# A change to a kernel

A Trainium2 kernel in Tile. Each change is traced through the code before it is run; then its result is given, and at the end why.

## The inputs

From the reference program:

~~~python
D_MODEL = 1024
BATCH = 1
SEQ = 1024
DEPTH = 1
CHUNK = 64
BAND_CHUNKS = 9
ATTN_HEADS = 8
HEAD_DIM = 64
ATTN_WIDTH = ATTN_HEADS * HEAD_DIM
POOL_WINDOWS = (2, 4, 8, 16)
POOL_GROUPS = len(POOL_WINDOWS)
POOL_WIDTH = D_MODEL // 2
POOL_GROUP_DIM = POOL_WIDTH // POOL_GROUPS
MAX_REL_DIST = 256
N_REL = 2 * MAX_REL_DIST + 1
D_FF = 2816
CONV_WIDTH = 3
N_BRANCH = 2
IN_WIDTH = 3 * ATTN_WIDTH + POOL_WIDTH + N_BRANCH * D_MODEL
EPS = 1e-6
kernel_name = "hybrid_chunk_attn_pool_sandwich"
_drawn_inputs = setup_inputs
def setup_inputs(seed: int = 0) -> dict:
    key = jax.random.key(seed)
    ks = jax.random.split(key, 20)
    f32 = jnp.float32
    def nrm(k, shape, s):
        return jax.random.normal(k, shape, f32) * s
    return {
        "x": jax.random.normal(ks[0], (BATCH, SEQ, D_MODEL), f32),
        "norm_mix_pre": 1.0 + nrm(ks[1], (DEPTH, D_MODEL), 0.05),
        "w_in": nrm(ks[2], (DEPTH, D_MODEL, IN_WIDTH), D_MODEL ** -0.5),
        "b_gate": nrm(ks[3], (DEPTH, N_BRANCH * D_MODEL), 0.01),
        "rel_bias": nrm(ks[4], (DEPTH, ATTN_HEADS, N_REL), 0.1),
        "w_attn_out": nrm(ks[5], (DEPTH, ATTN_WIDTH, D_MODEL), ATTN_WIDTH ** -0.5),
        "w_pool_group": nrm(ks[6], (DEPTH, POOL_GROUPS, POOL_GROUP_DIM, POOL_GROUP_DIM), POOL_GROUP_DIM ** -0.5),
        "pool_scale": 1.0 + nrm(ks[7], (DEPTH, POOL_WIDTH), 0.1),
        "w_pool_out": nrm(ks[8], (DEPTH, POOL_WIDTH, D_MODEL), POOL_WIDTH ** -0.5),
        "w_o": nrm(ks[9], (DEPTH, D_MODEL, D_MODEL), D_MODEL ** -0.5),
        "norm_mix_post": 1.0 + nrm(ks[10], (DEPTH, D_MODEL), 0.05),
        "norm_ffn_pre": 1.0 + nrm(ks[11], (DEPTH, D_MODEL), 0.05),
        "w_up": nrm(ks[12], (DEPTH, D_MODEL, 2 * D_FF), D_MODEL ** -0.5),
        "conv_w": nrm(ks[13], (DEPTH, CONV_WIDTH, 2 * D_FF), CONV_WIDTH ** -0.5),
        "conv_b": nrm(ks[14], (DEPTH, 2 * D_FF), 0.01),
        "w_down": nrm(ks[15], (DEPTH, D_FF, D_MODEL), D_FF ** -0.5),
        "norm_ffn_post": 1.0 + nrm(ks[16], (DEPTH, D_MODEL), 0.05),
    }
def setup_inputs(seed=0):
    import zlib
    import numpy as np
    out = dict(_drawn_inputs(seed))
    spreads = {}
    factors = {'b_gate': 8.0, 'rel_bias': 6.42, 'conv_b': 7.049}
    for name, (base, spread) in spreads.items():
        noise = np.random.default_rng([zlib.crc32(name.encode()), seed]).standard_normal(out[name].shape)
        drawn = base * np.exp(spread * noise) if base else spread * noise
        out[name] = __import__('jax').numpy.asarray(drawn.astype(out[name].dtype))
    for name, factor in factors.items():
        out[name] = (out[name] * factor).astype(out[name].dtype)
    return out
~~~

## The kernel

This version passes the check below. Parts that the changes do not touch are left out, as marked.

~~~python
from contextlib import ExitStack
import numpy as np
import concourse.bass as bass
import concourse.tile as tile
from concourse import mybir
from concourse._compat import with_exitstack
from concourse.masks import make_identity
F32 = mybir.dt.float32
F32R = mybir.dt.float32r
AF = mybir.ActivationFunctionType
ALU = mybir.AluOpType
PSUM = bass.MemoryType.PSUM
DRAM = bass.MemoryType.DRAM
P = 128
S = 1024
D = 1024
H = 8
DH = 64
DFF = 2816
NG = DFF // P
POOL_WINDOWS = (2, 4, 8, 16)
EPS = 1e-6
C_GPRE = 0
C_BGATE = 8
C_PSCALE = 24
C_CB = 28
C_CW = 72
C_INV = 204
NCOL = 220
IN_PAIRS = (
# ... lines 31 to 36 left out
def trunk(ctx, tc, xq, xn, w_in, cols, bias, w_ao, w_pg, w_po, w_o, gpost, w_up, w_dn, out):
    nc = tc.nc
    A, V, G = nc.scalar, nc.vector, nc.gpsimd
    def pool(st, name, bufs, **kw):
        if kw.get("space") is not DRAM:
            kw["reuse_waits"] = "tile"
        return st.enter_context(tc.tile_pool(name=name, bufs=bufs, **kw))
    const = pool(ctx, "const", 1)
    rawp = pool(ctx, "rawp", 6)
    wsp = pool(ctx, "wsp", 4)
    dram = ctx.enter_context(tc.tile_pool(name="dram", bufs=1, space=DRAM))
    q_d = dram.tile([4, 2, P, S], F32, name="q_d")
    k_d = dram.tile([4, 2, P, S], F32, name="k_d")
    v_d = dram.tile([4, 2, P, 1024], F32, name="v_d")
    u_d = dram.tile([4, P, S], F32, name="u_d")
    sig_d = dram.tile([16, P, S], F32, name="sig_d")
    mx_d = dram.tile([4, 2, P, S], F32, name="mx_d")
    tb_d = dram.tile([8, P, S], F32, name="tb_d")
    x1_d = dram.tile([8, P, D], F32, name="x1_d")
    g_d = dram.tile([NG, 2, P, S], F32, name="g_d")
    cv = const.tile([P, NCOL], F32, name="cv")
    ident = const.tile([P, P], F32, name="ident")
    def raw_tile(name):
        return rawp.tile([P, 2048], F32, tag="raw", name=name)
    def split(hi, lo, src, eng=None):
        A.copy(hi, src)
        (eng or V).tensor_tensor(lo, src, hi.bitcast(F32), ALU.subtract)
    def mm3(ps, wh, wl, xh, xl, start, stop):
        n = len(wh)
        for i in range(n):
            for p, (a, b) in enumerate(((wh, xh), (wh, xl), (wl, xh))):
                nc.tensor.matmul(
                    ps, a[i], b[i],
                    start=start and i == 0 and p == 0,
                    stop=stop and i == n - 1 and p == 2,
                    skip_group_check=True,
                )
    def split_w(src, name, eng=None):
        wh = wsp.tile([P, 4, P], F32R, tag="wh", name=f"wh_{name}")
        wl = wsp.tile([P, 4, P], F32R, tag="wl", name=f"wl_{name}")
        split(wh, wl, src, eng)
        return wh, wl
    def half_product(raw, X, psp, name, t, evict):
        w = raw.rearrange("p (f q k c) -> p f q k c", f=2, q=2, k=4)
        acc = [psp.tile([P, 512], F32, tag="XY"[t], name=f"{name}_{f}{t}") for f in range(2)]
        for i in range(2):
            for f in range(2):
                wh, wl = split_w(w[:, f, i], f"{name}_{t}{i}{f}")
                th, tl = X[i, t]
                mm3(acc[f], [wh[:, k] for k in range(4)], [wl[:, k] for k in range(4)],
                    [th[:, k] for k in range(4)], [tl[:, k] for k in range(4)], i == 0, i == 1)
        for f in range(2):
            evict(f, t, acc[f], None)
    def operands(tp, q):
        T, X = {}, {}
        def sp(name, src, tag=None):
            tag = tag or name
            hi = tp.tile([P, 4, 512], F32R, tag=f"{tag}h", name=f"{name}h")
            lo = tp.tile([P, 4, 512], F32R, tag=f"{tag}l", name=f"{name}l")
            for c in range(2):
                split(hi[:, 2 * c:2 * c + 2], lo[:, 2 * c:2 * c + 2], src[:, 2 * c:2 * c + 2])
            T[name] = (hi, lo)
            return hi, lo
        def sub(o, a, b, eng):
            for c in range(2):
                s = slice(2 * c, 2 * c + 2)
                eng.tensor_tensor(o[:, s], a[:, s], b[:, s], ALU.subtract)
        b11, b12, b21, b22 = q[0, 0], q[0, 1], q[1, 0], q[1, 1]
        def quadrant(i, j):
            X[i, j] = sp(f"B{i + 1}{j + 1}", q[i, j], "T4" if (i, j) == (0, 1) else None)
        def rest():
            sub(b11, b12, b11, V)
            sp("T1", b11)
            sub(b12, b22, b12, V)
            sub(b11, b22, b11, V)
            sp("T2", b11)
            sp("T3", b12)
            sub(b21, b21, b11, V)
            sp("T4", b21)
            return T
        return X, quadrant, rest
    def strassen(raw, T, psp, tmp, name, evict):
        w = raw.rearrange("p (f q k c) -> p f q k c", f=2, q=2, k=4)
        w11, w12, w21, w22 = w[:, 0, 0], w[:, 0, 1], w[:, 1, 0], w[:, 1, 1]
        def st(n):
            return tmp.tile([P, 4, P], F32, tag="S", name=f"{n}_{name}", bufs=4)
        def pt(n):
            return tmp.tile([P, 512], F32, tag="pp", name=f"{n}_{name}", bufs=6)
        s1, s2, s3, s4 = st("s1"), st("s2"), st("s3"), st("s4")
        G.tensor_tensor(s1, w21, w22, ALU.add)
        G.tensor_tensor(s2, s1, w11, ALU.subtract)
        G.tensor_tensor(s4, w12, s2, ALU.subtract)
        G.tensor_tensor(s3, w11, w21, ALU.subtract)
        X = psp.tile([P, 512], F32, tag="X", name=f"X_{name}")
        Y = psp.tile([P, 512], F32, tag="Y", name=f"Y_{name}")
        Z = psp.tile([P, 512], F32, tag="Z", name=f"Z_{name}")
        def prod(ps, wsrc, tn, start, n):
            wh, wl = split_w(wsrc, f"{n}_{name}")
            th, tl = T[tn]
            mm3(ps, [wh[:, i] for i in range(4)], [wl[:, i] for i in range(4)],
                [th[:, i] for i in range(4)], [tl[:, i] for i in range(4)], start, True)
        p1, p5, u2 = pt("p1"), pt("p5"), pt("u2")
        prod(X, w11, "B11", True, "1")
        A.copy(p1, X)
        prod(Y, s1, "T1", True, "5")
        A.copy(p5, Y)
        prod(X, s2, "T2", False, "6")
        A.copy(u2, X)
        prod(Y, s4, "B22", False, "3")
        evict(0, 1, Y, u2)
        prod(X, s3, "T3", False, "7")
        evict(1, 1, X, p5)
        prod(Z, w12, "B21", True, "2")
        evict(0, 0, Z, p1)
        prod(X, w22, "T4", False, "4")
        evict(1, 0, X, None)
    def rstd_of(r, ssq, tmp, n):
        v = tmp.tile([P, n], F32, tag="rs_v", name="rs_v")
        s = tmp.tile([P, n], F32, tag="rs_s", name="rs_s")
        a = tmp.tile([P, n], F32, tag="rs_a", name="rs_a")
        V.tensor_scalar(v, ssq, 1.0 / D, EPS, ALU.mult, ALU.add)
        A.activation(s, v, AF.Sqrt)
        V.reciprocal(r, s)
        if n == 1:
            V.scalar_tensor_tensor(a, r, r, v, ALU.mult, ALU.mult)
        else:
            V.tensor_tensor(a, r, r, ALU.mult)
            V.tensor_tensor(a, a, v, ALU.mult)
        V.tensor_scalar(a, a, -0.5, 1.5, ALU.mult, ALU.add)
        V.tensor_tensor(r, r, a, ALU.mult)
    with ExitStack() as ph:
        Tp = pool(ph, "Tp1", 1)
        tmp = pool(ph, "tmp1", 2)
        psp = pool(ph, "ps1", 2, space=PSUM)
        raws = {}
        def load_win(pi):
            raws[pi] = raw_tile(f"win{pi}")
            nc.sync.dma_start(raws[pi], w_in[pi])
        q = {}
        nc.sync.dma_start(cv, cols)
        for ij in ((0, 0), (0, 1), (1, 0), (1, 1)):
            t = raw_tile("xq")
            q[ij] = t.rearrange("p (k n) -> p k n", k=4)
            nc.sync.dma_start(t, xq[ij[0], ij[1]])
            if ij == (0, 0):
                load_win(0)
        load_win(1)
        make_identity(nc, ident)
        ones = const.tile([P, 1], F32, name="ones")
        G.memset(ones, 1.0)
        zeros = const.tile([P, 8], F32, name="zeros")
        G.memset(zeros, 0.0)
        def half_tile(name):
            return tmp.tile([P, 512], F32, tag="pp", bufs=6, name=name)
        def out_tile(f, dt=F32):
            return tmp.tile([P, 512], dt, tag="hl", bufs=4, name=f)
        ssq = psp.tile([P, 512], F32, tag="m", name="ssq")
        nc.tensor.matmul(ssq[:, 0:8], ident, zeros, start=True, stop=False, skip_group_check=True)
        X, quadrant, rest = operands(Tp, q)
        for i, j in ((0, 0), (0, 1), (1, 0), (1, 1)):
            t = q[i, j]
            for k in range(4):
                sq = half_tile("sq")
                A.activation(sq, t[:, k], AF.Square)
                for b in range(4):
                    nc.tensor.matmul(ssq[:, 4 * j + b:4 * j + b + 1], sq[:, b * P:(b + 1) * P], ones,
                                     start=False, stop=i == 1 and j == 1 and k == 3 and b == 3,
                                     skip_group_check=True)
                c = C_GPRE + 4 * i + k
                V.tensor_scalar(t[:, k], t[:, k], cv[:, c:c + 1], None, ALU.mult)
            quadrant(i, j)
        r8 = tmp.tile([P, 8], F32, tag="r8", name="r8")
        rstd_of(r8, ssq[:, 0:8], tmp, 8)
        rstd_b = tmp.tile([P, S], F32, tag="rstd_b", name="rstd_b", bufs=1)
        for j in range(2):
            rb = half_tile("rb").rearrange("p (b c) -> p b c", b=4)
            V.tensor_copy(rb, r8[:, 4 * j:4 * j + 4].unsqueeze(2).to_broadcast([P, 4, P]))
            rps = psp.tile([P, 512], F32, tag="m", name="rps")
            for b in range(4):
                nc.tensor.matmul(rps[:, b * P:(b + 1) * P], rb[:, b], ident, start=True, stop=True)
            A.copy(rstd_b[:, 512 * j:512 * j + 512], rps)
        def store_split(hd, ld, src):
            hi, lo = out_tile("hi", F32R), out_tile("lo", F32R)
            split(hi, lo, src)
            nc.sync.dma_start(hd, hi.bitcast(F32))
            nc.sync.dma_start(ld, lo.bitcast(F32))
        def evict_in(fb):
            def evict(f, t, ps, add):
                b = fb[f]
                s = slice(512 * t, 512 * t + 512)
                d = half_tile(f"d{b}_{t}")
                src = ps
                if add is not None:
                    V.tensor_tensor(d, ps, add, ALU.add)
                    src = d
                if b < 4:
                    V.scalar_tensor_tensor(d, src, DH ** -0.5, rstd_b[:, s], ALU.mult, ALU.mult)
                    store_split(q_d[b, 0][:, s], q_d[b, 1][:, s], d)
                    return
                V.tensor_tensor(d, src, rstd_b[:, s], ALU.mult)
                if b < 8:
                    store_split(k_d[b - 4, 0][:, s], k_d[b - 4, 1][:, s], d)
                elif b < 12:
                    pv = psp.tile([P, 512], F32, tag="m", name="vps")
                    for i in range(4):
                        nc.tensor.transpose(pv[:, i * P:(i + 1) * P], d[:, i * P:(i + 1) * P], ident)
                    pv = pv.rearrange("p (k h d) -> p k h d", k=4, h=2)
                    vt = tmp.tile([P, 4, 2, 2, DH], F32R, tag="o", bufs=3, name="vt")
                    split(vt[:, :, :, 0, :], vt[:, :, :, 1, :], pv)
                    nc.sync.dma_start(v_d[b - 8, t], vt.bitcast(F32).rearrange("p k h a d -> p (k h a d)"))
                elif b < 16:
                    nc.sync.dma_start(u_d[b - 12][:, s], d)
                else:
                    c = C_BGATE + b - 16
                    A.activation(d, d, AF.Sigmoid, bias=cv[:, c:c + 1])
                    nc.sync.dma_start(sig_d[b - 16][:, s], d)
            return evict
        def pooled_load(m):
            u = tmp.tile([P, S], F32, tag="o", name=f"u{m}", bufs=3)
            nc.sync.dma_start(u, u_d[m])
            return u
        def pooled_path(m, u):
            w = POOL_WINDOWS[m]
            src = u
            step = 1
            while step < w:
                dst = tmp.tile([P, S], F32, tag="o", bufs=3, name=f"pl{m}_{step}")
                V.tensor_copy(dst[:, :step], src[:, :step])
                V.tensor_tensor(dst[:, step:], src[:, step:], src[:, :S - step], ALU.add)
                src = dst
                step *= 2
            e = w - 1
            V.tensor_tensor(src[:, :e], src[:, :e], cv[:, C_INV:C_INV + e], ALU.mult)
            V.tensor_tensor(src[:, :e], src[:, :e], u[:, :e], ALU.subtract)
            V.scalar_tensor_tensor(src[:, e:], src[:, e:], 1.0 / w, u[:, e:], ALU.mult, ALU.subtract)
            wg = tmp.tile([P, P], F32, tag="S", bufs=4, name=f"wg{m}")
            nc.sync.dma_start(wg, w_pg[m])
            wgh = wsp.tile([P, P], F32R, tag="wh", name=f"wgh{m}")
            wgl = wsp.tile([P, P], F32R, tag="wl", name=f"wgl{m}")
            split(wgh, wgl, wg)
            for j in range(2):
                s = slice(512 * j, 512 * j + 512)
                ph_ = wsp.tile([P, 512], F32R, tag="wh", name=f"pdh{m}")
                pl_ = wsp.tile([P, 512], F32R, tag="wl", name=f"pdl{m}")
                split(ph_, pl_, src[:, s])
                ps = psp.tile([P, 512], F32, tag="m", name=f"mxp{m}")
                mm3(ps, [wgh], [wgl], [ph_], [pl_], True, True)
                mo = half_tile(f"mo{m}")
                A.activation(mo, ps, AF.Identity, scale=cv[:, C_PSCALE + m:C_PSCALE + m + 1])
                store_split(mx_d[m, 0][:, s], mx_d[m, 1][:, s], mo)
        for pi, fb in enumerate(IN_PAIRS):
            for n in (pi + 1, pi + 2):
                if n < len(IN_PAIRS) and n not in raws and pi >= 1:
                    load_win(n)
            u = pooled_load(pi - 7) if 7 <= pi < 11 else None
            if pi == 0:
                ev = evict_in(fb)
                for t in range(2):
                    half_product(raws[0], X, psp, "i0", t, ev)
                T = rest()
            else:
                strassen(raws[pi], T, psp, tmp, f"i{pi}", evict_in(fb))
            if u is not None:
                pooled_path(pi - 7, u)
    atp = ExitStack()
    ap_ = pool(atp, "atp", 1, side="right")
    ath = ap_.tile([P, 4, S], F32R, name="ath")
    atl = ap_.tile([P, 4, S], F32R, name="atl")
    sgp = pool(atp, "sgp", 2, side="right")
    def load_block(wsrc, m, name):
        wr = sgp.tile([P, 4, P], F32, tag="wr", name=f"wr_{name}{m}")
        nc.sync.dma_start(wr, wsrc[m])
        return wr
    def out_block(wr, m, xh, xl, ps_tile, name, eng=None):
        wh, wl = split_w(wr, f"{name}{m}", eng)
        r = []
        for j in range(2):
            ps = ps_tile()
            s = slice(512 * j, 512 * j + 512)
            mm3(ps, [wh[:, i] for i in range(4)], [wl[:, i] for i in range(4)],
                [xh[:, i, s] for i in range(4)], [xl[:, i, s] for i in range(4)], True, True)
            r.append((s, ps))
        return r
    with ExitStack() as ph:
# ... lines 321 to 324 left out
        mxh = atn.tile([P, 4, S], F32R, name="mxh", bufs=1)
        mxl = atn.tile([P, 4, S], F32R, name="mxl", bufs=1)
        PT = []
        for i in range(2):
            pth = atn.tile([P, 6, 256], F32R, name=f"pth{i}", bufs=1)
            ptl = atn.tile([P, 6, 256], F32R, name=f"ptl{i}", bufs=1)
# ... lines 331 to 334 left out
        def yb_tile():
            return psf.tile([P, 512], F32, tag="yb", name="ybp")
        vvs, heads, ybs = {}, {}, {}
        def load_pair(m):
            vv = rawp.tile([P, 8, 2, 2, DH], F32R, tag="raw", name=f"vv{m}")
            nc.sync.dma_start(vv.bitcast(F32).rearrange("p (t k) h a d -> p t (k h a d)", t=2),
                              v_d[m].rearrange("t p n -> p t n"))
            vvs[m] = vv
        def load_head(h):
            m, e = h // 2, h % 2
            r = slice(e * 64, e * 64 + 64)
            qs = atn.tile([P, S], F32R, tag="qs", name=f"qs{h}")
            kh = atn.tile([P, S], F32R, tag="kh", name=f"kh{h}")
            kl = atn.tile([P, S], F32R, tag="kl", name=f"kl{h}")
# ... lines 349 to 353 left out
            bt = atn.tile([P, 640], F32, tag="bt", name=f"bt{h}")
# ... lines 355 to 358 left out
        def load_yb(m):
            sg = sgp.tile([P, S], F32, tag="sg", name=f"sgb{m}")
            nc.sync.dma_start(sg, sig_d[8 + m])
            ybs[m] = sg, load_block(w_po, m, "yb")
        def head(h):
# ... lines 364 to 366 left out
            for J in range(4):
                pth, ptl = PT[J % 2]
                pes = []
                for a in range(2):
# ... lines 371 to 373 left out
                    pst = psS.tile([P, 1024], F32, tag="s", name="pst")
# ... lines 375 to 390 left out
                    sm = atn.tile([P, 640], F32, tag="sm", name="sm", bufs=3)
                    so = sm.rearrange("p (c n) -> p c n", c=2) if n == 640 else sm[:, :n]
                    st = atn.tile([P, 4], F32, tag="st", name="st", bufs=4)
                    V.tensor_tensor_reduce(so, sv, bv, -1.0, 3e38, ALU.add, ALU.min, st[:, 0:1])
                    pe = atn.tile([P, 640], F32, tag="pe", name="pe", bufs=4)
# ... lines 396 to 409 left out
                for runs in banks:
                    tp = psT.tile([P, 512], F32, tag="t", name="tp")
# ... lines 412 to 425 left out
                if J % 2 == 0:
                    f = psf.tile([P, 512], F32, tag="f", name="f")
# ... lines 428 to 439 left out
                sm2 = atn.tile([P, 512], F32, tag="sm2", name="sm2")
# ... lines 441 to 444 left out
        def yb_block(m):
            sg, wr = ybs[m]
            for s, ps in out_block(wr, m, mxh, mxl, yb_tile, "yb", G):
                V.tensor_tensor(sg[:, s], ps, sg[:, s], ALU.mult)
            nc.sync.dma_start(tb_d[m], sg)
# ... lines 450 to 465 left out
    mix = [[mp.tile([P, 8, 512], F32R, name=f"mix{j}{x}") for x in "hl"] for j in range(2)]
    wopa = pool(mixp, "wopa", 4)
    wo = []
    def load_wo(k2):
        raw = raw_tile(f"wo{k2}")
        nc.sync.dma_start(raw.rearrange("p (k n) -> p k n", k=2),
                          w_o[2 * k2:2 * k2 + 2].rearrange("k p n -> p k n"))
        return raw
    def split_wo(raw, wop):
        for k in range(2):
            hi = wop.tile([P, D], F32R, tag="woh", name="woh")
            lo = wop.tile([P, D], F32R, tag="wol", name="wol")
            split(hi, lo, raw[:, k * D:(k + 1) * D])
            wo.append((hi, lo))
    with ExitStack() as ph:
# ... lines 481 to 483 left out
        def load_ya(m):
            sg = yp.tile([P, S], F32, tag="sga", name=f"sga{m}")
            nc.sync.dma_start(sg, sig_d[m])
            tb = yp.tile([P, S], F32, tag="tb", name=f"tb{m}")
            nc.sync.dma_start(tb, tb_d[m])
            yas[m] = sg, tb, load_block(w_ao, m, "ya")
        load_ya(0)
        wraw = [load_wo(k2) for k2 in range(4)]
        for m in range(8):
# ... lines 493 to 495 left out
            for j, (s, ps) in enumerate(out_block(wr, m, ath, atl,
                                                  lambda: psy.tile([P, 512], F32, tag="y", name="y"), "ya")):
                V.tensor_tensor(sg[:, s], ps, sg[:, s], ALU.mult)
                V.tensor_tensor(tb[:, s], sg[:, s], tb[:, s], ALU.add)
                split(mix[j][0][:, m], mix[j][1][:, m], tb[:, s])
            if m in (2, 5):
                split_wo(wraw[m // 3], wopa)
    atp.close()
    wopb = pool(mixp, "wopb", 4)
    for k2 in range(2, 4):
        split_wo(wraw[k2], wopb)
    raws = {}
    def load_wup(g):
        raws[g] = raw_tile(f"wup{g}")
        nc.sync.dma_start(raws[g], w_up[g])
    q = {(i, j): raw_tile(f"h2_{i}{j}").rearrange("p (k n) -> p k n", k=4)
         for i, j in ((0, 0), (1, 0), (0, 1), (1, 1))}
    with ExitStack() as ph:
        tmp = pool(ph, "tmp4", 2, side="right")
        psw = pool(ph, "psw", 3, space=PSUM)
        pst4 = pool(ph, "pst4", 1, space=PSUM)
        gp = tmp.tile([P, D], F32, name="gp", bufs=1)
        gf = tmp.tile([P, D], F32, name="gf", bufs=1)
        nc.sync.dma_start(gp, gpost[0:1].to_broadcast([P, D]))
        nc.sync.dma_start(gf, gpost[1:2].to_broadcast([P, D]))
        xts = {}
        def load_x(t):
            xts[t] = tmp.tile([P, D], F32, tag="xt", name=f"xt{t}")
            nc.sync.dma_start(xts[t], xn[t])
        load_x(0)
        load_wup(0)
        load_wup(1)
        for t in range(8):
            if t < 7:
                load_x(t + 1)
            xt = xts[t]
            ps = psw.tile([P, D], F32, tag="wo", name=f"wops{t}")
            mh, ml = mix[t // 4]
            sl = slice((t % 4) * P, (t % 4) * P + P)
            for k in range(8):
                for x, (a, b) in enumerate(((mh, 0), (mh, 1), (ml, 0))):
                    for c in range(2):
                        nc.tensor.matmul(ps[:, 512 * c:512 * c + 512], a[:, k, sl],
                                         wo[k][b][:, 512 * c:512 * c + 512],
                                         start=k == 0 and x == 0, stop=k == 7 and x == 2)
            st = tmp.tile([P, 4], F32, tag="st4", name=f"st{t}")
            x1 = tmp.tile([P, D], F32, tag="x1", name=f"x1_{t}")
            tg = tmp.tile([P, D], F32, tag="tg", name=f"tg{t}", bufs=1)
            A.activation(x1, ps, AF.Square, accum_out=st[:, 0:1])
            V.tensor_tensor(tg, ps, gp, ALU.mult)
            rstd_of(st[:, 1:2], st[:, 0:1], tmp, 1)
            V.scalar_tensor_tensor(x1, tg, st[:, 1:2], xt, ALU.mult, ALU.add)
            nc.sync.dma_start(x1_d[t], x1)
            A.activation(xt, x1, AF.Square, accum_out=st[:, 2:3])
            V.tensor_tensor(tg, x1, gf, ALU.mult)
            rstd_of(st[:, 3:4], st[:, 2:3], tmp, 1)
            V.tensor_scalar(xt, tg, st[:, 3:4], None, ALU.mult)
            tp = pst4.tile([P, D], F32, tag="tp4", name=f"tp{t}")
            for b in range(8):
                nc.tensor.transpose(tp[:, b * P:(b + 1) * P], xt[:, b * P:(b + 1) * P], ident)
            js = slice((t % 4) * P, (t % 4) * P + P)
            for i in range(2):
                A.copy(q[i, t // 4][:, :, js],
                       tp[:, 512 * i:512 * i + 512].rearrange("p (k n) -> p k n", k=4))
    mixp.close()
    with ExitStack() as ph:
        Tp = pool(ph, "Tp5", 1)
        tmp = pool(ph, "tmp5", 2)
        psp = pool(ph, "ps5", 2, space=PSUM)
        X, quadrant, rest = operands(Tp, q)
        for i, j in ((0, 0), (1, 0), (0, 1), (1, 1)):
            quadrant(i, j)
        for g in range(NG):
            for n in (g + 1, g + 2):
                if n < NG and n not in raws:
                    load_wup(n)
            hu = [tmp.tile([P, S], F32, tag="hu", name=f"hu{g}_{f}", bufs=3) for f in range(2)]
            def evict(f, t, ps, add, hu=hu):
                d = hu[f][:, 512 * t:512 + 512 * t]
                if add is None:
                    A.copy(d, ps)
                else:
                    V.tensor_tensor(d, ps, add, ALU.add)
            if g == 0:
                for t in range(2):
                    half_product(raws[0], X, psp, "u0", t, evict)
                T = rest()
# ... lines 583 to 585 left out
            for f in range(2):
                b = g + NG * f
                c = tmp.tile([P, S], F32, tag="hc", name=f"hc{g}_{f}", bufs=3)
                A.activation(c, hu[f], AF.Identity, scale=cv[:, C_CW + 88 + b:C_CW + 89 + b],
                             bias=cv[:, C_CB + b:C_CB + b + 1])
                for i in range(2):
                    n = 2 - i
                    w = C_CW + 44 * i + b
                    V.scalar_tensor_tensor(c[:, n:], hu[f][:, :S - n], cv[:, w:w + 1], c[:, n:],
                                           ALU.mult, ALU.add)
                hc.append(c)
            A.activation(hc[1], hc[1], AF.Gelu_apprx_tanh)
            V.tensor_tensor(hc[0], hc[0], hc[1], ALU.mult)
            split(hc[1].bitcast(F32R), hc[0].bitcast(F32R), hc[0])
            nc.sync.dma_start(g_d[g, 0], hc[1])
            nc.sync.dma_start(g_d[g, 1], hc[0])
    with ExitStack() as ph:
        gpl = pool(ph, "gpl", 12)
        wdp = pool(ph, "wdp", 4)
        tmp = pool(ph, "tmp6", 2)
        psd = pool(ph, "psd", 4, space=PSUM)
        gp = tmp.tile([P, D], F32, name="gp6", bufs=1)
        nc.sync.dma_start(gp, gpost[2:3].to_broadcast([P, D]))
        NC2 = NG // 2
        gg, wr = {}, {}
        def load_dn(n):
            hh, k2 = divmod(n, NC2)
            wr[n] = raw_tile(f"wd{n}")
            nc.sync.dma_start(wr[n].rearrange("p (k n) -> p k n", k=2),
                              w_dn[2 * k2:2 * k2 + 2].rearrange("k p n -> p k n"))
            t = []
            for x in range(2):
                g2 = gpl.tile([P, 2, 512], F32R, tag=f"g{x}", name=f"g{x}_{n}")
                nc.sync.dma_start(g2.bitcast(F32),
                                  g_d[2 * k2:2 * k2 + 2, x, :, 512 * hh:512 * hh + 512]
                                  .rearrange("k p n -> p k n"))
                t.append(g2)
            gg[n] = t
        def load_x1(tt):
            x1 = tmp.tile([P, D], F32, tag="x16", name=f"x16_{tt}")
            nc.sync.dma_start(x1, x1_d[tt])
            return x1
        load_dn(0)
        for hh in range(2):
            pss = [psd.tile([P, D], F32, tag="dn", name=f"dn{hh}_{t}") for t in range(4)]
            for k2 in range(NC2):
                n = hh * NC2 + k2
                for a in (n + 1, n + 2):
                    if a < 2 * NC2 and a not in gg:
                        load_dn(a)
                wd = []
                for k in range(2):
                    hi = wdp.tile([P, D], F32R, tag="wdh", name=f"wdh{n}")
                    lo = wdp.tile([P, D], F32R, tag="wdl", name=f"wdl{n}")
                    split(hi, lo, wr[n][:, k * D:(k + 1) * D])
                    wd.append((hi, lo))
                for t in range(4):
                    sl = slice(t * P, t * P + P)
                    for k in range(2):
                        for x, (a, b) in enumerate(((0, 0), (0, 1), (1, 0))):
                            for c in range(2):
                                nc.tensor.matmul(
                                    pss[t][:, 512 * c:512 * c + 512], gg[n][a][:, k, sl],
                                    wd[k][b][:, 512 * c:512 * c + 512],
                                    start=k2 == 0 and k == 0 and x == 0,
                                    stop=k2 == NC2 - 1 and k == 1 and x == 2)
            for t in range(4):
                tt = 4 * hh + t
                ps = pss[t]
                x1 = load_x1(tt)
                st = tmp.tile([P, 4], F32, tag="st6", name=f"st6_{tt}")
                o = tmp.tile([P, D], F32, tag="o6", name=f"o6_{tt}")
                sq = tmp.tile([P, D], F32, tag="sq6", name=f"sq6_{tt}", bufs=1)
                A.activation(sq, ps, AF.Square, accum_out=st[:, 0:1])
                V.tensor_tensor(o, ps, gp, ALU.mult)
                rstd_of(st[:, 1:2], st[:, 0:1], tmp, 1)
                V.scalar_tensor_tensor(o, o, st[:, 1:2], x1, ALU.mult, ALU.add)
                nc.sync.dma_start(out[tt], o)
def _layout(inp):
    a = {k: np.asarray(v) for k, v in inp.items()}
    x = a["x"][0]
    r = {}
    r["xq"] = x.T.reshape(2, 4, P, 2, 512).transpose(0, 3, 2, 1, 4).reshape(2, 2, P, 2048)
    r["xn"] = x.reshape(8, P, D)
    def pairs(w, pr):
        nb = w.shape[1] // P
        w = w.reshape(2, 4, P, nb, P)
        w = w[:, :, :, np.array(pr)]
        return w.transpose(3, 2, 4, 0, 1, 5).reshape(len(pr), P, 2048)
    r["w_in"] = pairs(a["w_in"][0], IN_PAIRS)
    inv = np.broadcast_to((1.0 / np.arange(1, 17)).astype(np.float32)[:, None], (16, P))
    cw = a["conv_w"][0].reshape(3 * 44, P)
    r["cols"] = np.concatenate([
        a["norm_mix_pre"][0].reshape(8, P), a["b_gate"][0].reshape(16, P),
        a["pool_scale"][0].reshape(4, P), a["conv_b"][0].reshape(44, P), cw, inv], 0).T
    idx = np.clip(np.arange(P)[:, None] + 512 - np.arange(640)[None, :], -256, 256) + 256
    r["bias"] = a["rel_bias"][0][:, idx]
    def blocks(w):
        return w.reshape(4, P, 8, P).transpose(2, 1, 0, 3)
    r["w_ao"] = blocks(a["w_attn_out"][0])
    r["w_pg"] = a["w_pool_group"][0]
    r["w_po"] = blocks(a["w_pool_out"][0])
    r["w_o"] = a["w_o"][0].reshape(8, P, D)
    r["gpost"] = np.concatenate([a["norm_mix_post"], a["norm_ffn_pre"], a["norm_ffn_post"]], 0)
    r["w_up"] = pairs(a["w_up"][0], [(i, NG + i) for i in range(NG)])
    r["w_dn"] = a["w_down"][0].reshape(NG, P, D)
    return {k: np.ascontiguousarray(v) for k, v in r.items()}
def kernel(**inputs):
    import concourse.bacc as bacc
    from concourse.bass_utils import run_bass_kernel_spmd
    nc = bacc.Bacc("TRN2", target_bir_lowering=False, num_devices=1, dynamic_dma_scratch_size=1024)
    arrays, args = {}, []
    for name, a in _layout(inputs).items():
        arrays[f"in_{name}"] = a
        args.append(nc.dram_tensor(f"in_{name}", a.shape, mybir.dt.from_np(a.dtype),
                                   kind="ExternalInput").ap())
    args.append(nc.dram_tensor("out_0_dram", (8, P, D), F32, kind="ExternalOutput").ap())
    with tile.TileContext(nc) as tc:
        trunk(tc, *args)
    r = run_bass_kernel_spmd(nc, [arrays], core_ids=[0])
    return r.results[0]["out_0_dram"].reshape(1, S, D)
~~~

## The check

Each version is built for the chip and then run in the instruction-level simulator with its race detector on. The run must end, and the outputs must be finite and agree with the reference within bounds. A version can fail by a data race, a semaphore race, a deadlock, NaN or inf, wrong values, a read of memory that it has not written, or a refusal by the build. The simulator fills memory that was never written with NaN and refuses most reads of bytes that still belong to an earlier tile. Tile gives a tile its slot at its first write; tiles of one tag take their slots in the order in which the code first writes them, while other ready work may be reordered; a deadlock over slots is found when the kernel is built.

## Change 1, to the kernel above

~~~diff
--- before.py
+++ after.py
@@ -20,13 +20,12 @@
 NG = DFF // P
 POOL_WINDOWS = (2, 4, 8, 16)
 EPS = 1e-6
-C_GPRE = 0
-C_BGATE = 8
-C_PSCALE = 24
-C_CB = 28
-C_CW = 72
-C_INV = 204
-NCOL = 220
+C_BGATE = 0
+C_PSCALE = 16
+C_CB = 20
+C_CW = 64
+C_INV = 196
+NCOL = 212
 IN_PAIRS = (
     [(0, 4), (1, 5), (2, 6), (3, 7)]
     + [(12, 13), (14, 15)]
@@ -34,7 +33,7 @@
     + [(16 + m, 24 + m) for m in range(8)]
 )
 @with_exitstack
-def trunk(ctx, tc, xq, xn, w_in, cols, bias, w_ao, w_pg, w_po, w_o, gpost, w_up, w_dn, out):
+def trunk(ctx, tc, xn, w_in, cols, bias, w_ao, w_pg, w_po, w_o, gains, w_up, w_dn, out):
     nc = tc.nc
     A, V, G = nc.scalar, nc.vector, nc.gpsimd
     def pool(st, name, bufs, **kw):
@@ -164,6 +163,14 @@
             V.tensor_tensor(a, a, v, ALU.mult)
         V.tensor_scalar(a, a, -0.5, 1.5, ALU.mult, ALU.add)
         V.tensor_tensor(r, r, a, ALU.mult)
+    def transpose_to(q, src, t, ps_tile):
+        js = slice((t % 4) * P, (t % 4) * P + P)
+        for i in range(2):
+            ps = ps_tile()
+            for b in range(4):
+                c = (4 * i + b) * P
+                nc.tensor.transpose(ps[:, b * P:(b + 1) * P], src[:, c:c + P], ident)
+            A.copy(q[i, t // 4][:, :, js], ps.rearrange("p (k n) -> p k n", k=4))
     with ExitStack() as ph:
         Tp = pool(ph, "Tp1", 1)
         tmp = pool(ph, "tmp1", 2)
@@ -172,52 +179,41 @@
         def load_win(pi):
             raws[pi] = raw_tile(f"win{pi}")
             nc.sync.dma_start(raws[pi], w_in[pi])
-        q = {}
+        def load_x1(t):
+            xt = tmp.tile([P, D], F32, tag="o", name=f"x{t}", bufs=4)
+            nc.sync.dma_start(xt, xn[t])
+            return xt
+        xts = [load_x1(0)]
+        gb = tmp.tile([P, D], F32, tag="o", name="gb", bufs=4)
+        nc.sync.dma_start(gb, gains[0:1].to_broadcast([P, D]))
+        xts.append(load_x1(1))
+        load_win(0)
         nc.sync.dma_start(cv, cols)
-        for ij in ((0, 0), (0, 1), (1, 0), (1, 1)):
-            t = raw_tile("xq")
-            q[ij] = t.rearrange("p (k n) -> p k n", k=4)
-            nc.sync.dma_start(t, xq[ij[0], ij[1]])
-            if ij == (0, 0):
-                load_win(0)
-        load_win(1)
         make_identity(nc, ident)
-        ones = const.tile([P, 1], F32, name="ones")
-        G.memset(ones, 1.0)
-        zeros = const.tile([P, 8], F32, name="zeros")
-        G.memset(zeros, 0.0)
         def half_tile(name):
             return tmp.tile([P, 512], F32, tag="pp", bufs=6, name=name)
         def out_tile(f, dt=F32):
             return tmp.tile([P, 512], dt, tag="hl", bufs=4, name=f)
-        ssq = psp.tile([P, 512], F32, tag="m", name="ssq")
-        nc.tensor.matmul(ssq[:, 0:8], ident, zeros, start=True, stop=False, skip_group_check=True)
+        q = {(i, j): raw_tile(f"xq{i}{j}").rearrange("p (k n) -> p k n", k=4)
+             for i, j in ((0, 0), (1, 0), (0, 1), (1, 1))}
         X, quadrant, rest = operands(Tp, q)
-        for i, j in ((0, 0), (0, 1), (1, 0), (1, 1)):
-            t = q[i, j]
-            for k in range(4):
-                sq = half_tile("sq")
-                A.activation(sq, t[:, k], AF.Square)
-                for b in range(4):
-                    nc.tensor.matmul(ssq[:, 4 * j + b:4 * j + b + 1], sq[:, b * P:(b + 1) * P], ones,
-                                     start=False, stop=i == 1 and j == 1 and k == 3 and b == 3,
-                                     skip_group_check=True)
-                c = C_GPRE + 4 * i + k
-                V.tensor_scalar(t[:, k], t[:, k], cv[:, c:c + 1], None, ALU.mult)
-            quadrant(i, j)
-        r8 = tmp.tile([P, 8], F32, tag="r8", name="r8")
-        rstd_of(r8, ssq[:, 0:8], tmp, 8)
-        rstd_b = tmp.tile([P, S], F32, tag="rstd_b", name="rstd_b", bufs=1)
-        for j in range(2):
-            rb = half_tile("rb").rearrange("p (b c) -> p b c", b=4)
-            V.tensor_copy(rb, r8[:, 4 * j:4 * j + 4].unsqueeze(2).to_broadcast([P, 4, P]))
-            rps = psp.tile([P, 512], F32, tag="m", name="rps")
-            for b in range(4):
-                nc.tensor.matmul(rps[:, b * P:(b + 1) * P], rb[:, b], ident, start=True, stop=True)
-            A.copy(rstd_b[:, 512 * j:512 * j + 512], rps)
-        def store_split(hd, ld, src):
+        def norm_in(t):
+            if t < 6:
+                xts.append(load_x1(t + 2))
+            xt = xts[t]
+            st = tmp.tile([P, 2], F32, tag="st1", name=f"st1_{t}")
+            sq = tmp.tile([P, D], F32, tag="o", name="sq", bufs=4)
+            A.activation(sq, xt, AF.Square, accum_out=st[:, 0:1])
+            rstd_of(st[:, 1:2], st[:, 0:1], tmp, 1)
+            V.scalar_tensor_tensor(xt, xt, st[:, 1:2], gb, ALU.mult, ALU.mult)
+            transpose_to(q, xt, t, lambda: psp.tile([P, 512], F32, tag="m", name="xps"))
+        def store_split(hd, ld, src, scale=None):
             hi, lo = out_tile("hi", F32R), out_tile("lo", F32R)
-            split(hi, lo, src)
+            if scale is None:
+                split(hi, lo, src)
+            else:
+                A.activation(hi, src, AF.Copy, scale=scale)
+                V.scalar_tensor_tensor(lo, src, scale, hi.bitcast(F32), ALU.mult, ALU.subtract)
             nc.sync.dma_start(hd, hi.bitcast(F32))
             nc.sync.dma_start(ld, lo.bitcast(F32))
         def evict_in(fb):
@@ -225,34 +221,31 @@
                 b = fb[f]
                 s = slice(512 * t, 512 * t + 512)
                 d = half_tile(f"d{b}_{t}")
-                src = ps
                 if add is not None:
                     V.tensor_tensor(d, ps, add, ALU.add)
-                    src = d
+                elif b < 16:
+                    A.copy(d, ps)
                 if b < 4:
-                    V.scalar_tensor_tensor(d, src, DH ** -0.5, rstd_b[:, s], ALU.mult, ALU.mult)
-                    store_split(q_d[b, 0][:, s], q_d[b, 1][:, s], d)
-                    return
-                V.tensor_tensor(d, src, rstd_b[:, s], ALU.mult)
-                if b < 8:
+                    store_split(q_d[b, 0][:, s], q_d[b, 1][:, s], d, DH ** -0.5)
+                elif b < 8:
                     store_split(k_d[b - 4, 0][:, s], k_d[b - 4, 1][:, s], d)
                 elif b < 12:
                     pv = psp.tile([P, 512], F32, tag="m", name="vps")
                     for i in range(4):
                         nc.tensor.transpose(pv[:, i * P:(i + 1) * P], d[:, i * P:(i + 1) * P], ident)
                     pv = pv.rearrange("p (k h d) -> p k h d", k=4, h=2)
-                    vt = tmp.tile([P, 4, 2, 2, DH], F32R, tag="o", bufs=3, name="vt")
+                    vt = tmp.tile([P, 4, 2, 2, DH], F32R, tag="o", bufs=4, name="vt")
                     split(vt[:, :, :, 0, :], vt[:, :, :, 1, :], pv)
                     nc.sync.dma_start(v_d[b - 8, t], vt.bitcast(F32).rearrange("p k h a d -> p (k h a d)"))
                 elif b < 16:
                     nc.sync.dma_start(u_d[b - 12][:, s], d)
                 else:
                     c = C_BGATE + b - 16
-                    A.activation(d, d, AF.Sigmoid, bias=cv[:, c:c + 1])
+                    A.activation(d, ps if add is None else d, AF.Sigmoid, bias=cv[:, c:c + 1])
                     nc.sync.dma_start(sig_d[b - 16][:, s], d)
             return evict
         def pooled_load(m):
-            u = tmp.tile([P, S], F32, tag="o", name=f"u{m}", bufs=3)
+            u = tmp.tile([P, S], F32, tag="o", name=f"u{m}", bufs=4)
             nc.sync.dma_start(u, u_d[m])
             return u
         def pooled_path(m, u):
@@ -260,7 +253,7 @@
             src = u
             step = 1
             while step < w:
-                dst = tmp.tile([P, S], F32, tag="o", bufs=3, name=f"pl{m}_{step}")
+                dst = tmp.tile([P, S], F32, tag="o", bufs=4, name=f"pl{m}_{step}")
                 V.tensor_copy(dst[:, :step], src[:, :step])
                 V.tensor_tensor(dst[:, step:], src[:, step:], src[:, :S - step], ALU.add)
                 src = dst
@@ -291,8 +284,13 @@
             u = pooled_load(pi - 7) if 7 <= pi < 11 else None
             if pi == 0:
                 ev = evict_in(fb)
-                for t in range(2):
-                    half_product(raws[0], X, psp, "i0", t, ev)
+                for j in range(2):
+                    for t in range(4 * j, 4 * j + 4):
+                        norm_in(t)
+                    for i in range(2):
+                        quadrant(i, j)
+                    half_product(raws[0], X, psp, "i0", j, ev)
+                    load_win(j + 1)
                 T = rest()
             else:
                 strassen(raws[pi], T, psp, tmp, f"i{pi}", evict_in(fb))
@@ -513,15 +511,30 @@
     with ExitStack() as ph:
         tmp = pool(ph, "tmp4", 2, side="right")
         psw = pool(ph, "psw", 3, space=PSUM)
-        pst4 = pool(ph, "pst4", 1, space=PSUM)
+        pst4 = pool(ph, "pst4", 2, space=PSUM)
         gp = tmp.tile([P, D], F32, name="gp", bufs=1)
         gf = tmp.tile([P, D], F32, name="gf", bufs=1)
-        nc.sync.dma_start(gp, gpost[0:1].to_broadcast([P, D]))
-        nc.sync.dma_start(gf, gpost[1:2].to_broadcast([P, D]))
+        nc.sync.dma_start(gp, gains[1:2].to_broadcast([P, D]))
+        nc.sync.dma_start(gf, gains[2:3].to_broadcast([P, D]))
         xts = {}
         def load_x(t):
             xts[t] = tmp.tile([P, D], F32, tag="xt", name=f"xt{t}")
             nc.sync.dma_start(xts[t], xn[t])
+        pss = []
+        def norms(t, xt, ps):
+            st = tmp.tile([P, 4], F32, tag="st4", name=f"st{t}")
+            x1 = tmp.tile([P, D], F32, tag="x1", name=f"x1_{t}")
+            tg = tmp.tile([P, D], F32, tag="tg", name=f"tg{t}", bufs=1)
+            A.activation(x1, ps, AF.Square, accum_out=st[:, 0:1])
+            V.tensor_tensor(tg, ps, gp, ALU.mult)
+            rstd_of(st[:, 1:2], st[:, 0:1], tmp, 1)
+            V.scalar_tensor_tensor(x1, tg, st[:, 1:2], xt, ALU.mult, ALU.add)
+            nc.sync.dma_start(x1_d[t], x1)
+            A.activation(xt, x1, AF.Square, accum_out=st[:, 2:3])
+            V.tensor_tensor(tg, x1, gf, ALU.mult)
+            rstd_of(st[:, 3:4], st[:, 2:3], tmp, 1)
+            V.tensor_scalar(xt, tg, st[:, 3:4], None, ALU.mult)
+            transpose_to(q, xt, t, lambda: pst4.tile([P, 512], F32, tag="tp4", name="tp4"))
         load_x(0)
         load_wup(0)
         load_wup(1)
@@ -538,25 +551,10 @@
                         nc.tensor.matmul(ps[:, 512 * c:512 * c + 512], a[:, k, sl],
                                          wo[k][b][:, 512 * c:512 * c + 512],
                                          start=k == 0 and x == 0, stop=k == 7 and x == 2)
-            st = tmp.tile([P, 4], F32, tag="st4", name=f"st{t}")
-            x1 = tmp.tile([P, D], F32, tag="x1", name=f"x1_{t}")
-            tg = tmp.tile([P, D], F32, tag="tg", name=f"tg{t}", bufs=1)
-            A.activation(x1, ps, AF.Square, accum_out=st[:, 0:1])
-            V.tensor_tensor(tg, ps, gp, ALU.mult)
-            rstd_of(st[:, 1:2], st[:, 0:1], tmp, 1)
-            V.scalar_tensor_tensor(x1, tg, st[:, 1:2], xt, ALU.mult, ALU.add)
-            nc.sync.dma_start(x1_d[t], x1)
-            A.activation(xt, x1, AF.Square, accum_out=st[:, 2:3])
-            V.tensor_tensor(tg, x1, gf, ALU.mult)
-            rstd_of(st[:, 3:4], st[:, 2:3], tmp, 1)
-            V.tensor_scalar(xt, tg, st[:, 3:4], None, ALU.mult)
-            tp = pst4.tile([P, D], F32, tag="tp4", name=f"tp{t}")
-            for b in range(8):
-                nc.tensor.transpose(tp[:, b * P:(b + 1) * P], xt[:, b * P:(b + 1) * P], ident)
-            js = slice((t % 4) * P, (t % 4) * P + P)
-            for i in range(2):
-                A.copy(q[i, t // 4][:, :, js],
-                       tp[:, 512 * i:512 * i + 512].rearrange("p (k n) -> p k n", k=4))
+            if t:
+                norms(t - 1, xts[t - 1], pss[t - 1])
+            pss.append(ps)
+        norms(7, xts[7], pss[7])
     mixp.close()
     with ExitStack() as ph:
         Tp = pool(ph, "Tp5", 1)
@@ -605,7 +603,7 @@
         tmp = pool(ph, "tmp6", 2)
         psd = pool(ph, "psd", 4, space=PSUM)
         gp = tmp.tile([P, D], F32, name="gp6", bufs=1)
-        nc.sync.dma_start(gp, gpost[2:3].to_broadcast([P, D]))
+        nc.sync.dma_start(gp, gains[3:4].to_broadcast([P, D]))
         NC2 = NG // 2
         gg, wr = {}, {}
         def load_dn(n):
@@ -613,14 +611,11 @@
             wr[n] = raw_tile(f"wd{n}")
             nc.sync.dma_start(wr[n].rearrange("p (k n) -> p k n", k=2),
                               w_dn[2 * k2:2 * k2 + 2].rearrange("k p n -> p k n"))
-            t = []
-            for x in range(2):
-                g2 = gpl.tile([P, 2, 512], F32R, tag=f"g{x}", name=f"g{x}_{n}")
-                nc.sync.dma_start(g2.bitcast(F32),
-                                  g_d[2 * k2:2 * k2 + 2, x, :, 512 * hh:512 * hh + 512]
-                                  .rearrange("k p n -> p k n"))
-                t.append(g2)
-            gg[n] = t
+            g2 = (gpl if n else rawp).tile([P, 4, 512], F32R, tag="g" if n else "raw", name=f"g2_{n}")
+            nc.sync.dma_start(g2.bitcast(F32),
+                              g_d[2 * k2:2 * k2 + 2, :, :, 512 * hh:512 * hh + 512]
+                              .rearrange("k x p n -> p (k x) n"))
+            gg[n] = g2
         def load_x1(tt):
             x1 = tmp.tile([P, D], F32, tag="x16", name=f"x16_{tt}")
             nc.sync.dma_start(x1, x1_d[tt])
@@ -635,8 +630,8 @@
                         load_dn(a)
                 wd = []
                 for k in range(2):
-                    hi = wdp.tile([P, D], F32R, tag="wdh", name=f"wdh{n}")
-                    lo = wdp.tile([P, D], F32R, tag="wdl", name=f"wdl{n}")
+                    wt = (wdp if n else rawp).tile([P, 2, D], F32R, tag="wd" if n else "raw", name=f"wd{n}")
+                    hi, lo = wt[:, 0], wt[:, 1]
                     split(hi, lo, wr[n][:, k * D:(k + 1) * D])
                     wd.append((hi, lo))
                 for t in range(4):
@@ -645,7 +640,7 @@
                         for x, (a, b) in enumerate(((0, 0), (0, 1), (1, 0))):
                             for c in range(2):
                                 nc.tensor.matmul(
-                                    pss[t][:, 512 * c:512 * c + 512], gg[n][a][:, k, sl],
+                                    pss[t][:, 512 * c:512 * c + 512], gg[n][:, 2 * k + a, sl],
                                     wd[k][b][:, 512 * c:512 * c + 512],
                                     start=k2 == 0 and k == 0 and x == 0,
                                     stop=k2 == NC2 - 1 and k == 1 and x == 2)
@@ -665,7 +660,6 @@
     a = {k: np.asarray(v) for k, v in inp.items()}
     x = a["x"][0]
     r = {}
-    r["xq"] = x.T.reshape(2, 4, P, 2, 512).transpose(0, 3, 2, 1, 4).reshape(2, 2, P, 2048)
     r["xn"] = x.reshape(8, P, D)
     def pairs(w, pr):
         nb = w.shape[1] // P
@@ -676,7 +670,7 @@
     inv = np.broadcast_to((1.0 / np.arange(1, 17)).astype(np.float32)[:, None], (16, P))
     cw = a["conv_w"][0].reshape(3 * 44, P)
     r["cols"] = np.concatenate([
-        a["norm_mix_pre"][0].reshape(8, P), a["b_gate"][0].reshape(16, P),
+        a["b_gate"][0].reshape(16, P),
         a["pool_scale"][0].reshape(4, P), a["conv_b"][0].reshape(44, P), cw, inv], 0).T
     idx = np.clip(np.arange(P)[:, None] + 512 - np.arange(640)[None, :], -256, 256) + 256
     r["bias"] = a["rel_bias"][0][:, idx]
@@ -686,7 +680,7 @@
     r["w_pg"] = a["w_pool_group"][0]
     r["w_po"] = blocks(a["w_pool_out"][0])
     r["w_o"] = a["w_o"][0].reshape(8, P, D)
-    r["gpost"] = np.concatenate([a["norm_mix_post"], a["norm_ffn_pre"], a["norm_ffn_post"]], 0)
+    r["gains"] = np.concatenate([a["norm_mix_pre"], a["norm_mix_post"], a["norm_ffn_pre"], a["norm_ffn_post"]], 0)
     r["w_up"] = pairs(a["w_up"][0], [(i, NG + i) for i in range(NG)])
     r["w_dn"] = a["w_down"][0].reshape(NG, P, D)
     return {k: np.ascontiguousarray(v) for k, v in r.items()}
~~~

### Trace

1. The diff in order.
 - Column constants: the norm_mix_pre gains leave `cols`, so offsets shift by 8 and NCOL becomes 212.
 - Signature: `xq` goes, and `gpost` becomes `gains`, with four rows.
 - `transpose_to`: new helper, eight transposes through two one-bank PSUM tiles, copied into `q`.
 - Phase 1 setup: `x{t}`, `gb` and `sq` all take tag "o", now `bufs=4`. The ones, zeros, r8 and rstd_b tiles go, and the `q` raw tiles are filled by ScalarE.
 - `norm_in`, `store_split` with a scale, and an `evict_in` without rstd_b; `vt`, `u` and `pl` get `bufs=4`.
 - The pi == 0 loop interleaves norm, quadrant, product and `load_win(j + 1)`.
 - Phase 4: `norms` is delayed by one trip, and pst4 holds two one-bank tiles.
 - Phase 6: `g2` and `wt` are merged tiles; those of n = 0 sit in rawp under tag "raw".
 - `_layout`: cols, gains and xq.

2. Columns. b_gate 0..15, pool_scale 16..19, conv_b 20..63, conv_w 64 to 64+132 = 196, inv 196..211. The constants are 0, 16, 20, 64, 196 and 212. The literal `C_CW + 88 + b` stays relative. Rows of `gains`: 0 mix_pre, 1 mix_post, 2 ffn_pre, 3 ffn_post; the slices 0:1, 1:2, 2:3 and 3:4 match their uses.

3. `transpose_to`. For i=0, b=0..3 it reads columns 0..511 of `src`, for i=1 columns 512..1023. Destination `q[i, t // 4][:, :, js]` with k = b puts feature block 4i+b at row group k and tokens at `js`, the layout the removed `xq` had. Each PSUM tile is 2 KiB, one bank. Phase 1 PSUM: tags X, Y, Z and m at 2 bufs each make 8 banks. Phase 4: psw 3 x 2 banks plus pst4 2 x 1 bank make 8. Both fit.

4. Tag "o" in phase 1. Question: how many tiles are live at the first `sq`? By first writes in code order:
 - `xts = [load_x1(0)]`: x0, slot 1, written by DMA.
 - `gb = tmp.tile(... tag="o" ... bufs=4)`: slot 2, written by DMA.
 - `xts.append(load_x1(1))`: x1, slot 3.
 - `norm_in(0)`: `if t < 6: xts.append(load_x1(t + 2))` gives x2, slot 4.
 - `sq = tmp.tile([P, D], F32, tag="o", name="sq", bufs=4)` is first written by `A.activation(sq, xt, AF.Square, accum_out=st[:, 0:1])`. This is the fifth tile of a tag with four slots.

5. Which of the four can be released before that activation?
 - x0: the same activation reads it. Then `V.scalar_tensor_tensor(xt, xt, st[:, 1:2], gb, ...)` reads and writes it, then `nc.tensor.transpose` reads it. The scalar `st[:, 1:2]` comes from `rstd_of(st[:, 1:2], st[:, 0:1], tmp, 1)`, and `st[:, 0:1]` is the accumulator output of the very activation that waits for the slot.
 - gb: read by the multiply of every `norm_in`, up to t = 7.
 - x1: read in `norm_in(1)`, whose first step is a Square into the next `sq`. That tile is later in the tag order, and x3 stands before it too.
 - x2: read in `norm_in(2)`, later still.
 None has a last reader that can run before `sq` has a slot.

6. Could reordering help? Other ready work may move, but x2 is first written before `sq` in code order, and tiles of one tag keep that order. Even if a load were late, x2 has its place ahead of `sq`. The remaining ready work is win0, cv, the identity and nothing that reads a tag "o" tile. `half_product` needs `quadrant(0, 0)`, which needs q[0, 0], which needs the transposes of x0..x3. The wait is closed: sq0 waits for a release; the nearest release, x0, waits for the result of the sq0 activation. This holds on every schedule. The removed version sent its squares to `half_tile("sq")`, tag "pp" with six slots, and held no tile such as `gb` under "o".

7. Does `reuse_waits="tile"` or the pool default of 2 alter the count? Each allocation states `bufs=4`, so the tag has four slots of 4 KiB. Five are needed: gb, three x tiles and sq.

8. Tag "raw" in phase 1. Order of first writes: win0, q00, q10 (t = 0..3), win1, q01, q11, win2. Six slots hold the first six; win2 takes the slot of win0, whose last reader is the second `half_product`, placed earlier in code. No cycle there. In pi = 1 the loop loads win3 only, as 1 and 2 are in `raws`.

9. `half_product(..., j, ev)` reads `X[i, j]` for i = 0 and 1, both set by the two `quadrant(i, j)` calls before it. B12 lives under tag T4 and is read before `rest()` writes T4.

10. `evict_in`. With `add` None and b < 16 `A.copy(d, ps)` fills d; for b >= 16 the Sigmoid reads ps itself. Scaled split: hi = src/8 rounded, lo = src*scale - hi, with q scaled by DH ** -0.5 = 0.125. rstd is already in the operand, so its absence here is right.

11. Phase 4. `load_x(t + 1)` now stands before `norms(t - 1)`, and tag xt has 2 slots. At t = 1 xt2 waits for xt0, whose last readers are the transposes of `norms(0)`, later in code but not dependent on xt2. The x1_d store may stand behind that load, but no reader of xt0 needs the store. This can make progress. wops(t) and wops(t-1) fit in three buffers.

12. Phase 6. `"k x p n -> p (k x) n"` puts (k, x) at 2k + x, and the matmul reads `gg[n][:, 2 * k + a, sl]`. g2 is 4*512*4 = 8192 bytes and wt 2*1024*4 = 8192 bytes, equal to a raw slot. Raw order at n = 0: wd0, g2_0, wd1, wd2, wt, wt, six tiles in six slots; wd3 then waits for wd0, read by both splits. Sizes of gpl (12 x 8 KiB) and wdp (4 x 8 KiB) equal the former ones.

13. Weighing. Layout, indices, PSUM and the later phases hold. The one fault is step 5, certain at the first `norm_in`, and a cycle over slots is found while the kernel is built, before any value is computed. Space in phase 1 gains 4 KiB for "o" and loses the 4 KiB of rstd_b, so a refusal for space is unlikely to come ahead of it. The forecast is a deadlock.

Verdict before the run: it deadlocks (chance of passing: 3 in 100).

### Result

The version deadlocked.

~~~text
DeadlockException: Deadlock detected!
Tile sq_106 (needed by I-107, InstActivation from kernel.py::206) is waiting for a slot of tag 'o' of pool 'tmp1' (bufs=4); all of that tag's slots are held by gb_88, x0_86, x1_90, x2_103.
Tile wh_i0_100_425 (needed by I-427, InstTensorCopy from kernel.py::61) is waiting for a slot of tag 'wh' of pool 'wsp' (bufs=4); all of that tag's slots are held by wh_i0_000_225, wh_i0_001_241, wh_i0_010_257, wh_i0_011_273.
If the tiles on a line above must be live at the same time, raise bufs= for their tag or give some of them another tag.
  line 697, in kernel: with tile.TileContext(nc) as tc:
~~~

## Trying a fix

Steps 4 and 5 found this fault. The message's first line is theirs: sq_106, needed by I-107, waits on tag 'o' (bufs=4), held by gb_88, x0_86, x1_90 and x2_103. The wh_i0_100_425 line follows, since the matmuls holding the four 'wh' slots need quadrants that never form.

~~~diff
--- before.py
+++ after.py
@@ -199,10 +199,10 @@
         X, quadrant, rest = operands(Tp, q)
         def norm_in(t):
-            if t < 6:
-                xts.append(load_x1(t + 2))
             xt = xts[t]
             st = tmp.tile([P, 2], F32, tag="st1", name=f"st1_{t}")
             sq = tmp.tile([P, D], F32, tag="o", name="sq", bufs=4)
             A.activation(sq, xt, AF.Square, accum_out=st[:, 0:1])
+            if t < 6:
+                xts.append(load_x1(t + 2))
             rstd_of(st[:, 1:2], st[:, 0:1], tmp, 1)
             V.scalar_tensor_tensor(xt, xt, st[:, 1:2], gb, ALU.mult, ALU.mult)
~~~

The order under 'o' becomes x0, gb, x1, sq0, x2, sq1, x3. The first four fill the slots; x2 takes sq0's after its Square, and sq1 takes x0's after its transposes, neither needing a later tile. No byte is added. The risk is a second stall hidden behind this one: phase 4 loads x2 while `norms(0)` still follows in code, and phase 6 mixes tile kinds under 'raw'. Both counts close on paper, so passing is likely. Chance of passing: 84 in 100.

The patched version passed the check.

The run confirms that putting the first write of `sq` for `x0` ahead of that of `x2` in the order of tag `o` lets the build finish, and that no second stall follows in phases 4 and 6; the patched version was not run on a chip. The patch cures the fault for the check. It gives up only part of an overlap: the load of `x{t + 2}` now waits for a slot freed after a Square. A tag other than `o` for `sq` is another place to mend.

## Why change 1 failed

The deciding rule is that tiles of one tag are first written in the order of the code, so a tile cannot be passed over in favour of one behind it. It comes from the check's description; the slot count is in the code. Before the change the squares went to tag `pp`, and neither a gain tile nor prefetched rows of x sat under the tag of the scratch tile, so no Square waited for its own reader.

On a chip. The build stops while the instructions are being ordered, so no program exists and nothing reaches a chip.

The trace in hindsight. The forecast was right. Steps 4 and 5 decided it, and they hold. Step 6 carried the stall through `quadrant(0, 0)` to `half_product`, which fits the second line on `wh`, though the trace did not predict that line.

One part of step 6 is false: its list of the remaining ready work leaves out the splits of `win0`. Only the matmuls of `half_product` need `quadrant(0, 0)`; the splits do not, and the message shows four `wh` tiles already held. They read no tile of tag `o`, so the conclusion stands.

The counts in steps 2, 3, 7, 8, 12 and 13 recount the same. The patched version keeps the column offsets, the PSUM layout and the merged phase 6 tiles, so its pass settles these doubts for the check. It also keeps the two `xt` slots of step 11, with `load_x(t + 1)` ahead of `norms(t - 1)` in the code, so the pass bears out that this can make progress. No step rested on left-out lines.

To carry over. When a prefetch, a long-lived constant and a scratch tile are put under one tag, list the tag's tiles in order of first write and count those whose last reader comes after the next tile's first write. If the last reader of every held tile depends on the tile still waiting, or on a tile that comes behind it in the tag's order, the build stops in a deadlock over slots.
